# A change to a kernel

A Trainium2 kernel in raw Bass. Each change is traced through the code before it is run; then its result is given, and at the end why.

## The inputs

From the reference program:

~~~python
D_MODEL = 1024
BATCH = 1
SEQ = 512
DEPTH = 2
CHUNK = 64
N_META = 16
META_PAD = CHUNK - N_META
N_A_LAYERS = DEPTH // 2
N_B_LAYERS = DEPTH - N_A_LAYERS
ROPE_THETA = 10000.0
NORM_EPS = 1e-6
NEG_INF = -1e30
RET_HEADS = 4
RET_QK_DIM = D_MODEL // RET_HEADS
RET_V_DIM = 2 * RET_QK_DIM
RET_QK_WIDTH = RET_HEADS * RET_QK_DIM
RET_VAL_WIDTH = RET_HEADS * RET_V_DIM
RET_IN_WIDTH = 2 * RET_QK_WIDTH + 2 * RET_VAL_WIDTH
SWA_HEAD_DIM = 64
SWA_Q_HEADS = D_MODEL // SWA_HEAD_DIM
SWA_KV_HEADS = 4
SWA_GROUP = SWA_Q_HEADS // SWA_KV_HEADS
SWA_WINDOW = 128
WINDOW_CHUNKS = SWA_WINDOW // CHUNK
KV_WIDTH = SWA_KV_HEADS * SWA_HEAD_DIM
N_GROUPS = 4
EXPERTS_PER_GROUP = 4
N_EXPERTS = N_GROUPS * EXPERTS_PER_GROUP
EXPERT_FF = 256
TOP_K_INNER = 2
kernel_name = "yoco_retention_swa_sink_hier_moe"
_drawn_inputs = setup_inputs
def setup_inputs(seed: int = 0) -> dict:
    key = jax.random.key(seed)
    ks = jax.random.split(key, 24)
    f32 = jnp.float32
    def nrm(k, shape, fan_in):
        return jax.random.normal(k, shape, f32) * (fan_in ** -0.5)
    def gain(k, shape):
        return 1.0 + 0.02 * jax.random.normal(k, shape, f32)
    return {
        "x": jax.random.normal(ks[0], (BATCH, SEQ, D_MODEL), f32),
        "meta_tokens": jax.random.normal(ks[1], (N_META, D_MODEL), f32),
        "ret_norm": gain(ks[2], (N_A_LAYERS, D_MODEL)),
        "ret_w_in": nrm(ks[3], (N_A_LAYERS, D_MODEL, RET_IN_WIDTH), D_MODEL),
        "ret_w_out": nrm(ks[4], (N_A_LAYERS, RET_VAL_WIDTH, D_MODEL), RET_VAL_WIDTH),
        "kv_norm": gain(ks[5], (D_MODEL,)),
        "kv_w": nrm(ks[6], (D_MODEL, 2 * KV_WIDTH), D_MODEL),
        "kv_b": 0.02 * jax.random.normal(ks[7], (2 * KV_WIDTH,), f32),
        "swa_norm": gain(ks[8], (N_B_LAYERS, D_MODEL)),
        "swa_w_q": nrm(ks[9], (N_B_LAYERS, D_MODEL, SWA_Q_HEADS * SWA_HEAD_DIM), D_MODEL),
        "swa_b_q": 0.02 * jax.random.normal(ks[10], (N_B_LAYERS, SWA_Q_HEADS * SWA_HEAD_DIM), f32),
        "swa_sinks": 0.5 * jax.random.normal(ks[11], (N_B_LAYERS, SWA_Q_HEADS), f32),
        "swa_w_o": nrm(ks[12], (N_B_LAYERS, SWA_Q_HEADS * SWA_HEAD_DIM, D_MODEL), SWA_Q_HEADS * SWA_HEAD_DIM),
        "swa_b_o": 0.02 * jax.random.normal(ks[13], (N_B_LAYERS, D_MODEL), f32),
        "moe_norm": gain(ks[14], (DEPTH, D_MODEL)),
        "moe_w_group": nrm(ks[15], (DEPTH, D_MODEL, N_GROUPS), D_MODEL),
        "moe_w_router": nrm(ks[16], (DEPTH, D_MODEL, N_EXPERTS), D_MODEL),
        "moe_w_gate": nrm(ks[17], (DEPTH, N_EXPERTS, D_MODEL, EXPERT_FF), D_MODEL),
        "moe_w_up": nrm(ks[18], (DEPTH, N_EXPERTS, D_MODEL, EXPERT_FF), D_MODEL),
        "moe_w_down": nrm(ks[19], (DEPTH, N_EXPERTS, EXPERT_FF, D_MODEL), EXPERT_FF),
        "final_norm": gain(ks[20], (D_MODEL,)),
    }
def setup_inputs(seed=0):
    import zlib
    import numpy as np
    out = dict(_drawn_inputs(seed))
    spreads = {}
    factors = {'kv_norm': 6.954,
     'swa_norm': 7.414,
     'swa_b_q': 5.684,
     'swa_sinks': 8.0,
     'final_norm': 8.7,
     'kv_b': 3.83,
     'swa_b_o': 8.0}
    for name, (base, spread) in spreads.items():
        noise = np.random.default_rng([zlib.crc32(name.encode()), seed]).standard_normal(out[name].shape)
        drawn = base * np.exp(spread * noise) if base else spread * noise
        out[name] = __import__('jax').numpy.asarray(drawn.astype(out[name].dtype))
    for name, factor in factors.items():
        out[name] = (out[name] * factor).astype(out[name].dtype)
    return out
~~~

## The kernel

This version passes the check below. Parts that the changes do not touch are left out, as marked.

~~~python
import numpy as np
from contextlib import ExitStack
import concourse.bass as bass
from concourse import mybir
D = 1024
KT = D // 128
SEQ, N_META, CHUNK = 512, 16, 64
POS = N_META + SEQ
NT = SEQ // 128
META = NT
HALF = POS // 2
HEADS, QK, VD = 4, 256, 512
KV_HEADS, HD = 4, 64
GROUPS, PER_GROUP = 4, 4
# ... lines 15 to 30 stand in the diff
    f = np.float32
    c = np.zeros((128, NCONST), f)
    c[:, C_ID:C_ID + 128] = np.eye(128)
    c[:, C_ONE:C_ONE + 128] = 1.0
# ... lines 35 to 44 stand in the diff
    c[:, C_EPS] = EPS
    r = np.zeros((128, NRT), f)
    inv = (f(10000.0) ** (-np.arange(128, dtype=f) / f(128))).astype(f)
    ang = np.arange(POS, dtype=f)[None, :] * inv[:, None]
    r[:, 0:POS], r[:, POS:2 * POS] = np.cos(ang), np.sin(ang)
    lg = np.log1p(-np.exp2(-5.0 - np.arange(HEADS)))
# ... lines 51 to 73 left out
        self.full, self.free = full, free
        self.total = [0] * 8
        self.at = {}
    def phase(self, order, rounds=1):
# ... lines 78 to 83 left out
        self.total = [self.total[k] + rounds * per[k] for k in range(8)]
# ... lines 85 to 87 left out
    def wait_free(self, eng, name, i=0):
# ... lines 89 to 91 left out
    def wait_full(self, eng, name, i=0):
        b, n, per = self.at[name]
        eng.wait_ge(self.full[b], i * per + (n + 1))
    def wait_read(self, eng, name, i=0):
        b, n, per = self.at[name]
        eng.wait_ge(self.free[b], i * per + (n + 1))
class Steps:
    def __init__(self, eng, sem):
        self.eng, self.sem, self.n, self.i, self.per, self.off = eng, sem, 0, None, 0, 0
    def rounds(self, i, per):
        self.i, self.per, self.off = i, per, 0
    def end(self, rounds):
        assert self.off == self.per, (self.off, self.per)
        self.n, self.i = self.n + rounds * self.per, None
    def count(self):
# ... lines 107 to 118 left out
def build(nc, a, out):
    F, I, R = mybir.dt.float32, mybir.dt.int32, mybir.dt.float32r
    ALU, ACT, AX = mybir.AluOpType, mybir.ActivationFunctionType, mybir.AxisListType
    X = AX.X
    ctx = ExitStack()
    with ctx:
        def sem(name):
            return ctx.enter_context(nc.semaphore(name))
        def sb(name, shape, dt=F):
            return ctx.enter_context(nc.sbuf_tensor(name, shape, dt))
        def col0(t):
            return 0 if t == META else N_META + 128 * t
        def rows(t):
            return N_META if t == META else 128
        con = sb("con", [128, NCONST])
        ident, ones, mean512, tri = (con[:, c:c + 128] for c in (C_ID, C_ONE, C_512, C_TRI))
        gains = sb("gains", [128, 5, KT])
        G_RET, G_KV, G_SWA, G_MOE = 0, 1, 2, (3, 4)
# ... lines 137 to 143 stand in the diff
        shared = (("ring", [128, RING, KT * 512]),
                  ("xT", [128, KT, POS]),
                  ("arena", [128, ARENA]))
        with ExitStack() as first:
            ring, xT, arena = (first.enter_context(nc.sbuf_tensor(n, shape, F)) for n, shape in shared)
# ... lines 149 to 167 left out
        cv = Carve()
        ret_xn = cv(5, D)
        cv.at = 0
# ... lines 171 to 177 left out
        VALUES = cv.at
# ... lines 179 to 190 left out
        def pieces(chunk):
            return chunk.rearrange("p (m k c) -> p m k c", m=4, c=128)
        w_raw = [pieces(ring[:, n]) for n in range(2)]
# ... lines 194 to 211 stand in the diff
        xTk = cv(KT, POS)
        kT2 = cv(4, POS)
# ... lines 214 to 223 left out
        wo_b = arena[:, 5 * D:5 * D + KT * 512].rearrange("p (k n) -> p k n", k=KT)
        cv = Carve()
        fo = cv(NT, D)
        fin_g = cv(D)
        slot_rows = nc.dram_tensor("slot_rows", (SLOTS, D), F).ap()
        slot_out = nc.dram_tensor("slot_out", (SLOTS, D), F).ap()
# ... lines 230 to 236 stand in the diff
            "w_hi_made", "w_lo_made", "x_hi_made", "x_lo_made", "y_hi_made", "y_split"))
        o_summed, sq_summed = sem("outputs_summed"), sem("squares_summed")
        s_const, s_zero, s_zeroed, s_rt, s_gains = (sem(n) for n in (
# ... lines 240 to 256 left out
        t_blocks, t_blocks_end = {}, {}
        def moe_plan(l):
            norm_plan(f"m{l}_", MOE_TILES[l])
# ... lines 260 to 268 stand in the diff
        t_norm1 = list(fl.total)
        fl.phase([(f"KV{t}", n) for n, t in enumerate(TILES5)])
# ... lines 271 to 285 left out
        def all_read(eng, totals):
            for b in range(8):
                if totals[b]:
                    eng.wait_ge(free[b], totals[b])
# ... lines 290 to 293 left out
        def sigs(names, tag):
            return {n: sem(f"{n}{tag}") for n in names.split()}
        nrm = {k: sigs("sq_done var_done rstd_done xn_done", k) for k in ("_r", "_m0", "_s", "_m1", "_f")}
# ... lines 297 to 303 stand in the diff
        q_rot, m_ready, p_exp, snk_exp, bo_added = (sem(n) for n in (
            "q_rotated", "max_ready", "p_exp", "sink_exp", "bo_added"))
        wo_b_in = sem("w_o_b_in")
# ... lines 307 to 319 stand in the diff
        def piece_number(z, i, c, m):
            return i * 12 + (12 + 4 * c + m + 1) if z == "r" else 12 * head_of(z, i) + 4 * c + m + 1
        def out_piece_number(n, m):
            return 12 * HEADS + 4 * n + m + 1
        def piece_arrived(eng, z, i, c, m):
            if c == V_C:
                eng.wait_ge(piece_in[1][m], i * 16 + 32 if z == "r" else 16 * head_of(z, i) + 16)
            else:
                late = 16 if c == G_ else 0
                eng.wait_ge(piece_in[0][m], i * 32 + (48 + late) if z == "r" else 32 * head_of(z, i) + 16 + late)
        def out_piece_arrived(eng, n, m):
            eng.wait_ge(piece_in[1 - n % 2][m], 16 * ((HEADS if n % 2 == 0 else 2 * HEADS) + n // 2 + 1))
        def out_chunk_used(eng, n):
            if n % 2:
                fl.wait_full(eng, f"W{n // 2}_4")
            else:
                eng.wait_ge(wo_used, n // 2 + 1)
        def flat(ap):
            return ap.rearrange("p a b -> p (a b)")
        def view(at, *shape):
            v = small[:, at:at + int(np.prod(shape))]
            if len(shape) == 1:
                return v
# ... lines 343 to 349 stand in the diff
         BASE, SL, SF) = ends[:-1]
# ... lines 351 to 369 stand in the diff
                per = fl.at[f"O{m}r"][2]
                eng.wait_ge(free[b], n * per + (at + 1))
        def head_pair(p):
            return (4 * (p // 2) + p % 2, 4 * (p // 2) + p % 2 + 2)
        def masks(l):
# ... lines 375 to 382 stand in the diff
                sp.dma_start(w_raw[slot][:, m].rearrange("p k c -> p (k c)"), src).then_inc(piece_in[slot][m], 16)
# ... lines 384 to 386 left out
            def head(z, i):
                w = a["w_ret"][1:HEADS]
                for m, last in enumerate(("Q1", "Q2", "K1", "K2")):
                    fl.wait_full(sp, last + z, i)
                    piece(0, m, w[bass.ds(i, 1), G_, m].rearrange("a p c -> p (a c)") if z == "r" else
                          a["w_ret"][head_of(z, i), G_, m])
                fl.wait_full(sp, "V4" + z, i)
# ... lines 394 to 396 left out
                for m in range(4):
                    fl.wait_full(sp, f"G{m}{z}", i)
# ... lines 399 to 404 left out
            for n in (2, 3):
# ... lines 406 to 467 stand in the diff
                sp.dma_start(out[0, 128 * t:128 * t + 128, :], fo[:, t, :]).then_inc(s_out, 16)
            sp.wait_ge(s_out, 16 * NT)
        @block.tensor
        def _(pe):
            mm = nc.tensor.matmul
# ... lines 473 to 568 left out
            for hf in range(2):
                groups = [(f"W{hf}_01", (0, 1)), (f"W{hf}_23", (2, 3)), (f"W{hf}_4", (META,))]
                for c in range(2):
# ... lines 572 to 574 left out
                    for name, tiles in groups:
# ... lines 576 to 578 left out
                        for g, t in enumerate(tiles):
                            at = slice(col0(t), col0(t) + rows(t))
# ... lines 581 to 592 left out
            def experts(l):
# ... lines 594 to 602 left out
                last.then_inc(full[0], 1)
                n = EXPERTS * (5 - l)
                pe.wait_ge(m["mask_ready"], 1)
# ... lines 606 to 683 stand in the diff
            for n, t in enumerate(TILES5):
                b, r = fl.bank(f"KT{t}"), rows(t)
# ... lines 686 to 689 left out
                last.then_inc(full[b], 1)
# ... lines 691 to 699 left out
            for t in range(NT):
# ... lines 701 to 716 left out
                def weigh(p):
                    fl.wait_read(pe, f"PT{t}_{p}")
                    for g in range(2):
                        hd = 2 * p + g
                        dst = ps[:, 6 + hd // 8, 64 * (hd % 8):64 * (hd % 8) + 64]
# ... lines 722 to 748 left out
                last.then_inc(full[2], 1)
                fl.wait_free(pe, f"WO{t}")
# ... lines 751 to 759 stand in the diff
                last.then_inc(full[4], 1)
# ... lines 761 to 763 left out
        def _(act):
# ... lines 765 to 789 left out
            def square_outputs(z, i):
                fl.wait_read(act, "MU" + z, i)
                nc.scalar.activation(flat(sq), flat(o_fm), ACT.Square).then_inc(squared, 1)
            def deviation(z, i):
                b = fl.bank("VAR" + z)
                fl.wait_full(act, "VAR" + z, i)
                nc.scalar.activation(halves(rs), pair(b), ACT.Sqrt, bias=con[:, C_EPS:C_EPS + 1]).then_inc(free[b], 1)
            def head(z, i):
                def copy_outputs(m):
                    b = fl.bank(f"O{m}{z}")
# ... lines 800 to 807 stand in the diff
                    fl.wait_full(act, last + z, i)
# ... lines 809 to 812 left out
                for name, t, n in (("V01", 0, 2), ("V23", 2, 2)):
                    b = fl.bank(name + z)
                    fl.wait_full(act, name + z, i)
                    nc.scalar.activation(v_tm[:, t:t + n, :], ps[:, b:b + 2, :], ACT.Copy).then_inc(free[b], 1)
# ... lines 817 to 859 left out
            def experts(l, ready):
                m = mo[l]
                squares(MOE_TILES[l], nrm[f"_m{l}"], moe_junk[l], ready)
                act.wait_ge(m["eg_in"], 1)
# ... lines 864 to 903 stand in the diff
            experts(0, after_retention)
            squares(TILES5, nrm["_s"], next_junk, lambda t: act.wait_ge(mo[0]["gath_used"], TILES5.index(t) + 1))
            for n, t in enumerate(TILES5):
                b, r = fl.bank(f"KT{t}"), rows(t)
                fl.wait_full(act, f"KT{t}")
                nc.scalar.activation(kT2[:, :, col0(t):col0(t) + r],
                                     ps[:, b, :].rearrange("p (j c) -> p j c", j=4)[:, :, 0:r], ACT.Copy)\
                    .then_inc(free[b], 1)
            def q_out(t):
                fl.wait_full(act, f"QT{t}")
                nc.scalar.activation(flat(qT1), flat(ps[:, 0:2, :]), ACT.Copy).then_inc(free[0], 1)
# ... lines 915 to 933 left out
        def _(dve):
# ... lines 935 to 944 left out
            def gained(dst, b, g, gain, c0, r):
                src = ps[:, b + g, :].rearrange("p (k c) -> p k c", k=4)[:, :, 0:r]
                return V_.tensor_tensor(dst[:, 4 * g:4 * g + 4, c0:c0 + r], src,
                                        gains[:, gain, 4 * g:4 * g + 4].unsqueeze(2).to_broadcast([128, 4, r]), ALU.mult)
# ... lines 949 to 982 left out
            def gated(z, i):
# ... lines 984 to 989 left out
                dst = yT[:, bass.ds(i * 4, 4), :] if z == "r" else yT[:, 4 * before[z]:4 * before[z] + 4, :]
# ... lines 991 to 1069 left out
            def experts(l):
# ... lines 1071 to 1087 left out
                def v(at, *shape):
                    return view(at, *shape)
# ... lines 1090 to 1128 left out
                before = v(PRE, 6, 16)
                step(V_.memset(before[:, 0, :], 0.0))
# ... lines 1131 to 1139 stand in the diff
                step(V_.tensor_tensor(v(BASE, 16), v(INCL, 16), v(NB, 16), ALU.subtract))
                step(V_.tensor_tensor(v(BASE, 16), v(BASE, 16), con[:, C_OVER:C_OVER + 16], ALU.add))
                step(V_.tensor_scalar(v(BASE, 16), v(BASE, 16), float(BLK), None, ALU.mult))
                sl, over = v(SL, nt, 16), v(OV, nt, 16)
                V_.tensor_tensor(sl, ps[:, 2, 0:16 * nt].rearrange("p (t e) -> p t e", e=16), before[:, 0:nt, :],
                                 ALU.add).then_inc(free[2], 1)
# ... lines 1146 to 1149 left out
                step(V_.tensor_tensor(sl, sl, over, ALU.add))
                for n, at in enumerate((MA, MB)):
# ... lines 1152 to 1199 stand in the diff
                    step(V_.scalar_tensor_tensor(h[0:r, t, :], gat[0:r, t, 0, :], v(W1, nt)[0:r, t:t + 1],
                                                 h[0:r, t, :], ALU.mult, ALU.add))
                    V_.scalar_tensor_tensor(h[0:r, t, :], gat[0:r, t, 1, :], v(W2, nt)[0:r, t:t + 1],
                                            h[0:r, t, :], ALU.mult, ALU.add).then_inc(m["gath_used"], 1)
# ... lines 1204 to 1322 left out
        def _(pool):
            G = nc.gpsimd
# ... lines 1325 to 1349 left out
            def experts(l):
# ... lines 1351 to 1353 left out
                if l == 0:
                    pool.wait_ge(s_zeroed, 32 * HEADS)
                for t in tiles:
                    r = rows(t)
# ... lines 1358 to 1365 stand in the diff
                        G.indirect_dma_start(gat[0:r, t, c, :], None, slot_out,
                                             bass.IndirectOffsetOnAxis(slot_i[0:r, c, t:t + 1], 0))\
# ... lines 1368 to 1371 left out
            for t in range(NT):
                pool.wait_ge(nrm["_s"]["xn_done"], t + 2)
                G.tensor_tensor(h[:, t, :], h[:, t, :], bo, ALU.add).then_inc(bo_added, 1)
            G.memset(flat(VX), 0.0).then_inc(VX_zero, 1)
# ... lines 1376 to 1394 left out
def _layout(i):
# ... lines 1396 to 1401 left out
        heads.append(np.stack([_pieces(x) for x in (qk, *vg)]))
# ... lines 1403 to 1407 left out
    gu = np.concatenate([i["moe_w_gate"], i["moe_w_up"]], axis=3)
# ... lines 1409 to 1428 left out
~~~

## The check

Each version is built for the chip and then run in the instruction-level simulator with its race detector on. The run must end, and the outputs must be finite and agree with the reference within bounds. A version can fail by a data race, a semaphore race, a deadlock, NaN or inf, wrong values, a read of memory that it has not written, or a refusal by the build. The simulator fills memory that was never written with NaN and refuses most reads of bytes that still belong to an earlier tile. The race detector takes semaphore waits and drains, with what follows from them, as order. Queue order serves between TensorE's matmuls and transposes, except in the row-tile case below; on another engine it does not order a compute instruction's write after an earlier compute instruction's read, whatever the distance. It also counts as data races, when nothing orders them, two engines on one PSUM bank and 32-partition quadrant, reads included; two matmuls from different row tiles of one tiling mode into one bank and quadrant; and two Pool instructions in which different Q7 cores both read or both write the same 16 partitions, the cores being counted from each operand's start partition. A wait on an engine's compute instruction covers its earlier compute instructions. Most reads of SBUF or PSUM bytes last written under another tensor's name are refused, padding included.

## Change 1, to the kernel above

~~~diff
--- before.py
+++ after.py
@@ -15,16 +15,21 @@
 EXPERTS = GROUPS * PER_GROUP
 FF = 256
 EPS = 1e-6
-BLK = 128
+BLK = 64
 RING = 3
-def blocks_needed(tokens):
-    return EXPERTS + (2 * tokens - 1) // BLK
-NBLK = [blocks_needed(POS), blocks_needed(SEQ)]
-MAXBLK = max(NBLK)
-SLOTS = MAXBLK * BLK
+SLOTS_W = 4
+def most_overflow(tokens):
+    return max(m + min(m * ((tokens - BLK - 1) // BLK), (2 * tokens - (BLK + 1) * m) // BLK)
+               for m in range(1, EXPERTS + 1) if (BLK + 1) * m <= 2 * tokens)
+OVER = most_overflow(POS)
+THRESH = (POS - 1) // BLK
+ROUNDS = (EXPERTS + OVER) // 2
+SLOTS = 2 * ROUNDS * BLK
+assert (EXPERTS + OVER) % 2 == 0 and ROUNDS % 2 == 0 and most_overflow(SEQ) <= OVER
 C_ID, C_ONE, C_512, C_TRI = 0, 128, 256, 384
-C_REV, C_THR, C_BLK, C_VALID, C_NH, C_EPS, C_FIRST, C_OVER = 512, 516, 521, 545, 550, 555, 556, 572
-NCONST = 588
+C_REV, C_THR, C_VALID, C_NH, C_EPS, C_FIRST, C_OVER, C_BLK, C_CAP, C_ROW = (
+    512, 516, 524, 529, 534, 535, 551, 567, 583, 584)
+NCONST = 586
 NRT = 2 * POS + HEADS * POS
 NST = 5 * 32 * 3 + 512
 def tables():
@@ -35,10 +40,13 @@
     c[:, C_512:C_512 + 128] = 1.0 / VD
     c[:, C_TRI:C_TRI + 128] = np.arange(128)[:, None] < np.arange(128)[None, :]
     c[:, C_REV:C_REV + 4] = [4, 3, 2, 1]
-    c[:, C_THR:C_THR + 4] = np.arange(1, 5) * BLK
+    c[:, C_THR:C_THR + THRESH] = np.arange(1, THRESH + 1) * BLK
     c[:, C_FIRST:C_FIRST + EXPERTS] = np.arange(EXPERTS) * BLK
     c[:, C_OVER:C_OVER + EXPERTS] = EXPERTS - 1 - np.arange(EXPERTS)
-    c[:, C_BLK:C_BLK + MAXBLK] = np.arange(MAXBLK)
+    c[:, C_BLK:C_BLK + OVER] = np.arange(OVER)
+    c[:, C_CAP] = EXPERTS
+    c[0, C_CAP] = EXPERTS - 1
+    c[:, C_ROW] = np.arange(128)
     c[:, C_VALID:C_VALID + 5] = 1.0
     c[N_META:, C_VALID + META] = 0.0
     c[:, C_NH:C_NH + 5] = -0.5
@@ -137,7 +145,7 @@
         wr = sb("wr", [128, 2, KT, 20])
         h = sb("h", [128, 5, D])
         ss, var, rstd = sb("ss", [128, 5]), sb("var", [128, 5]), sb("rstd", [128, 5])
-        eb_i = sb("eb_i", [1, 2, MAXBLK - EXPERTS], I)
+        w_row = sb("w_row", [128, 2, OVER], I)
         slot_i = sb("slot_i", [128, 2, 5], I)
         ps = ctx.enter_context(nc.psum_tensor("ps", [128, 8, 512], F))
         ARENA = 29440
@@ -194,18 +202,20 @@
         w_lo = [pieces(ring_r[:, n]) for n in range(2)]
         w_hi = [pieces(ring_r[:, 2]), pieces(w_hi_b[:, :])]
         cv = Carve()
-        down = cv(RING, 2, D)
-        xg = cv(RING, D)
-        xgT = cv(RING, KT, 128)
-        yo = cv(RING, D)
-        moe_junk = [arena[:, VALUES + KT * 512:VALUES + KT * 512 + D], arena[:, cv.at:cv.at + D]]
+        down = cv(SLOTS_W, 2, D)
+        gu_3 = cv(KT * 512)
+        xg = cv(2, D)
+        xgT = cv(2, KT, 128)
+        yo = cv(2, D)
+        th, hid1, hid = cv(2, FF), cv(FF), cv(2, FF)
+        hidT = cv(2, 128)
+        lg = cv(5, 20)
+        small = cv(1300)
+        next_junk = cv(D)
+        moe_junk = [arena[:, VALUES + KT * 512:VALUES + KT * 512 + D], arena[:, 15360:15360 + D]]
         cv.at = 5 * D + KT * POS
         gat = cv(5, 2, D)
-        next_junk = arena[:, cv.at:cv.at + D]
-        th, hid1, hid = cv(RING, FF), cv(FF), cv(RING, FF)
-        hidT = cv(2, 128)
-        lg = cv(5, 20)
-        small = cv(2200)
+        cv.at = 23932
         xn = cv(5, D)
         cv = Carve()
         xn1 = cv(5, D)
@@ -230,7 +240,7 @@
         full = [sem(f"bank_full{b}") for b in range(8)]
         free = [sem(f"bank_free{b}") for b in range(8)]
         fl = Fills(full, free)
-        w_in = [sem(f"weights_in{s}") for s in range(RING)]
+        kv_in, o_in, q_in = sem("w_kv_in"), sem("w_o_in"), [sem(f"w_q_in{c}") for c in range(2)]
         x_in = [sem(f"x_in_{t}") for t in range(5)]
         piece_in = [[sem(f"w_piece_in{n}_{m}") for m in range(4)] for n in range(2)]
         hi_made, lo_made, x_hi_made, x_lo_made, y_hi_made, y_split = (sem(n) for n in (
@@ -260,9 +270,9 @@
             fl.phase([(f"LG{l}", 0), (f"RK{l}", 2)])
             t_blocks[l] = list(fl.total)
             for b in (0, 5, 6, 7):
-                fl.total[b] += NBLK[l]
-            for b in (2, 3, 4):
-                fl.total[b] += len(range(b - 2, NBLK[l], RING))
+                fl.total[b] += ROUNDS
+            for b in (2, 3):
+                fl.total[b] += ROUNDS // 2
             t_blocks_end[l] = list(fl.total)
         moe_plan(0)
         norm_plan("n1_", TILES5)
@@ -297,7 +307,8 @@
         q_ready, k_ready, gt_done, squared, y_ready, wo_used = (sem(n) for n in (
             "q_ready", "k_ready", "gate_tanh_done", "squared", "y_ready", "w_out_used"))
         mo = [sigs("eg_in eg_out d_in d_out mask_ready eb_ready slot_ready scattered "
-                   "tanh_done y_out0 y_out1 y_out2 x_in0 x_in1 x_in2 down_in0 down_in1 down_in2 "
+                   "tanh_done y_out0 y_out1 x_in0 x_in1 down_in0 down_in1 down_in2 down_in3 "
+                   "gu_in0 gu_in1 gu_in2 gu_in3 "
                    "gathered0 gathered1 gathered2 gathered3 gathered4 gath_used", f"_{l}") for l in range(2)]
         s_swat, kr_ready, V_ready, VX_zero, VX_ready = (sem(n) for n in (
             "swa_tables_in", "k_rotated", "V_ready", "VX_zeroed", "VX_ready"))
@@ -307,13 +318,13 @@
         fin_done, s_out, fin_in = sem("final_done"), sem("out_stored"), sem("final_gain_in")
         dsem = {k: sem(f"dve_steps_{k}") for k in ("retention", "attention")}
         dsem_m = [sem(f"dve_steps_moe{l}") for l in range(2)]
-        N_M = [0, NBLK[0] + 4]
-        N_KV = NBLK[0]
-        N_Q, N_O = N_KV + 1, N_KV + 3
-        def w_at(n):
-            return ring[:, n % RING].rearrange("p (k c) -> p k c", k=KT)
-        def w_wait(eng, n, i=0):
-            eng.wait_ge(w_in[n % RING], i * 16 + 16 * (n // RING + 1))
+        def gu(k):
+            return gu_3 if k % SLOTS_W == 3 else ring[:, (k + 1) % RING if k % SLOTS_W < 2 else 0]
+        def by_row(w):
+            return w.rearrange("p (k c) -> p k c", k=KT)
+        w_kv, w_q, w_o = by_row(ring[:, 0]), [by_row(ring[:, 1 + c]) for c in range(2)], by_row(ring[:, 0])
+        def in_slot(k):
+            return 16 * (k // SLOTS_W + 1)
         QK_, V_C, G_ = 0, 1, 2
         def head_of(z, i):
             return {"a": 0, "r": i + 1, "s": HEADS - 1}[z]
@@ -343,7 +354,7 @@
             names = "abc"[:len(shape)]
             return v.rearrange(f"p ({' '.join(names)}) -> p {' '.join(names)}", **dict(zip(names[1:], shape[1:])))
         sizes = dict(MASK=80, OV=80, T1=5, TOP=5, EQ=20, OHG=20, EG=20, G44=80, SEL=20, M1=5, M2=5, OH1=20, OH2=20, DX=5,
-                     MA=80, MB=80, W1=5, W2=5, PRE=96, C5=80, NB=16, Z16=16, INCL=16, EB=16 * MAXBLK, EBS=MAXBLK,
+                     MA=80, MB=80, W1=5, W2=5, PRE=96, C5=16 * THRESH, NB=16, Z16=16, INCL=16, EB=16 * OVER, EBS=OVER,
                      BASE=16, SL=80, SF=10)
         ends = np.cumsum([0] + list(sizes.values())).tolist()
         (_, OV, T1, TOP, EQ, OHG, EG, G44, SEL, M1, M2, OH1, OH2, DX, MA, MB, W1, W2, PRE, C5, NB, Z16, INCL, EB, EBS,
@@ -351,19 +362,15 @@
         block = ctx.enter_context(nc.Block())
         B_ROWS, B_HID, B_YA, B_YB = 0, 5, 6, 7
         def gu_bank(k):
-            return 2 + k % RING
-        def block_count(l, b, k, i):
-            if b in (2, 3, 4):
-                return i + (t_blocks[l][b] + k // RING + 1)
-            return i * RING + (t_blocks[l][b] + k + 1)
-        def block_full(eng, l, b, k, i=0):
-            eng.wait_ge(full[b], block_count(l, b, k, i))
-        def block_read(eng, l, b, k, i=0):
-            eng.wait_ge(free[b], block_count(l, b, k, i))
-        def stage(k, i, unit=16):
-            return i * unit + unit * (k // RING + 1)
-        def block_index(k, i):
-            return slice(k, k + 1) if isinstance(i, int) else bass.ds(i * RING + k, 1)
+            return 2 + k % 2
+        def round_count(l, b, k):
+            return t_blocks[l][b] + (k // 2 if b in (2, 3) else k) + 1
+        def round_full(eng, l, b, k):
+            eng.wait_ge(full[b], round_count(l, b, k))
+        def round_read(eng, l, b, k):
+            eng.wait_ge(free[b], round_count(l, b, k))
+        def in_pair(k):
+            return 16 * (k // 2 + 1)
         def outputs_read(eng, n):
             for m in range(4):
                 b, at, _ = fl.at[f"O{m}a"]
@@ -375,8 +382,6 @@
             return view(0, EXPERTS * 5)
         @block.sync
         def _(sp):
-            def chunk(n, src):
-                sp.dma_start(ring[:, n % RING], src).then_inc(w_in[n % RING], 16)
             for t in range(NT):
                 sp.dma_start(h[:, t, :], a["x"][0, 128 * t:128 * t + 128, :]).then_inc(x_in[t], 16)
             def piece(slot, m, src):
@@ -406,62 +411,59 @@
                 out_chunk_used(sp, n - 2)
                 for m in range(4):
                     piece(1 - n % 2, m, a["w_ret_out"][n, m])
+            def gate_up_weights(l, k):
+                sp.dma_start(gu(k), a["w_gu"][l, k]).then_inc(mo[l][f"gu_in{k % SLOTS_W}"], 16)
+            def down_weights(l, k):
+                sp.dma_start(flat(down[:, k % SLOTS_W]), a["w_down"][l, k])\
+                    .then_inc(mo[l][f"down_in{k % SLOTS_W}"], 16)
             def first_weights(l, readers):
-                for k, used in readers:
+                for k, used in enumerate(readers):
                     used()
-                    chunk(N_M[l] + k, a["w_gu"][l, k])
-                for k in range(RING):
-                    sp.dma_start(flat(down[:, k]), a["w_down"][l, k]).then_inc(mo[l][f"down_in{k}"], 16)
+                    gate_up_weights(l, k)
+                    if k == 2:
+                        down_weights(l, 0)
+                        down_weights(l, 1)
+                down_weights(l, 2)
+                down_weights(l, 3)
             def experts(l):
                 m = mo[l]
-                gu_d, dn_d = a["w_gu"][l], a["w_down"][l]
-                x_blocks = slot_rows.rearrange("(b p) c -> b p c", p=BLK)
-                def load_rows(k, i):
-                    sp.dma_start(xg[:, k % RING, :], x_blocks[block_index(k, i)].rearrange("a p c -> p (a c)"))\
-                        .then_inc(m[f"x_in{k % RING}"], 16)
-                def load_block(k, i):
-                    if k < EXPERTS:
-                        e = block_index(k, i)
-                    else:
-                        e = sp.value_load(eb_i[0:1, l, k - EXPERTS:k - EXPERTS + 1], min_val=0, max_val=EXPERTS - 1)
-                        e = bass.ds(e, 1)
-                    block_full(sp, l, B_ROWS, k - RING, i)
-                    load_rows(k, i)
-                    block_full(sp, l, gu_bank(k), k - RING, i)
-                    chunk(N_M[l] + k, gu_d[e].rearrange("a p c -> p (a c)"))
-                    block_full(sp, l, B_YB, k - RING, i)
-                    sp.dma_start(flat(down[:, k % RING]), dn_d[e].rearrange("a p c -> p (a c)"))\
-                        .then_inc(m[f"down_in{k % RING}"], 16)
+                x_rounds = slot_rows.rearrange("(b p) c -> b p c", p=2 * BLK)
+                def load_rows(k):
+                    sp.dma_start(xg[:, k % 2, :], x_rounds[k]).then_inc(m[f"x_in{k % 2}"], 16)
                 sp.wait_ge(m["scattered"], 16 * 2 * (5 - l))
-                for k in range(RING):
-                    load_rows(k, 0)
-                rounds = EXPERTS // RING - 1
-                with sp.Fori(0, rounds) as i:
-                    for k in range(RING, 2 * RING):
-                        load_block(k, i)
-                sp.wait_ge(m["eb_ready"], 1)
-                for k in range(RING * (rounds + 1), NBLK[l]):
-                    load_block(k, 0)
-            first_weights(0, ((1, lambda: out_chunk_used(sp, 2)), (2, lambda: None),
-                              (0, lambda: out_chunk_used(sp, 3))))
+                for k in range(2):
+                    load_rows(k)
+                for k in range(2, ROUNDS):
+                    round_full(sp, l, B_ROWS, k - 2)
+                    load_rows(k)
+                    if 2 * k >= EXPERTS:
+                        continue
+                    round_full(sp, l, gu_bank(k), k - 2)
+                    for g in range(2):
+                        gate_up_weights(l, 2 * k + g)
+                    round_full(sp, l, B_YB, k - 2)
+                    for g in range(2):
+                        down_weights(l, 2 * k + g)
+            first_weights(0, (lambda: out_chunk_used(sp, 2), lambda: None,
+                              lambda: out_chunk_used(sp, 3), lambda: None))
             experts(0)
             sp.wait_ge(mo[0]["gath_used"], 5)
-            chunk(N_KV, a["w_kv"][0])
+            sp.dma_start(ring[:, 0], a["w_kv"][0]).then_inc(kv_in, 16)
             for dst, src in ((stab, a["t_swa"]), (sink_b, a["swa_sinks"][0].partition_broadcast(128)),
                              (kvb, a["kv_b"].partition_broadcast(128)),
                              (qb, a["swa_b_q"][0].partition_broadcast(128)),
                              (bo, a["swa_b_o"][0].partition_broadcast(128))):
                 sp.dma_start(dst, src).then_inc(s_swat, 16)
-            chunk(N_Q, a["w_q"][0])
-            chunk(N_Q + 1, a["w_q"][1])
+            for c in range(2):
+                sp.dma_start(ring[:, 1 + c], a["w_q"][c]).then_inc(q_in[c], 16)
             fl.wait_full(sp, f"KV{TILES5[-1]}")
-            chunk(N_O, a["w_o"][0])
+            sp.dma_start(ring[:, 0], a["w_o"][0]).then_inc(o_in, 16)
             sp.dma_start(flat(wo_b), a["w_o"][1]).then_inc(wo_b_in, 16)
-            first_weights(1, ((0, lambda: fl.wait_full(sp, f"Qa{NT - 1}")), (1, lambda: fl.wait_full(sp, f"Qb{NT - 1}")),
-                              (2, lambda: fl.wait_full(sp, f"WO{NT - 1}"))))
+            first_weights(1, (lambda: fl.wait_full(sp, f"Qa{NT - 1}"), lambda: fl.wait_full(sp, f"Qb{NT - 1}"),
+                              lambda: fl.wait_full(sp, f"WO{NT - 1}"), lambda: None))
             experts(1)
-            for j in range(RING):
-                sp.wait_ge(mo[1][f"y_out{j}"], 16 * (len(range(j, NBLK[1], RING)) + 1))
+            for j in range(2):
+                sp.wait_ge(mo[1][f"y_out{j}"], in_pair(ROUNDS - 1))
             sp.dma_start(fin_g, a["final_norm"].partition_broadcast(128)).then_inc(fin_in, 16)
             for t in range(NT):
                 sp.wait_ge(fin_done, t + 1)
@@ -606,78 +608,77 @@
                 mm(ps[:, 2, 0:n], tri, masks(l)[:, 0:n], start=True, stop=True)
                 mm(ps[:, 2, 128:128 + n], ones, masks(l)[:, 0:n], start=True, stop=True).then_inc(full[2], 1)
                 all_read(pe, t_blocks[l])
-                def rows_to_features(k, i):
-                    pe.wait_ge(m[f"x_in{k % RING}"], stage(k, i))
+                def rows_to_features(k):
+                    pe.wait_ge(m[f"x_in{k % 2}"], in_pair(k))
                     if k:
-                        block_read(pe, l, B_ROWS, k - 1, i)
+                        round_read(pe, l, B_ROWS, k - 1)
                     for c in range(KT):
                         last = nc.tensor.transpose(ps[:, c // 4, 128 * (c % 4):128 * (c % 4) + 128],
-                                                   xg[:, k % RING, 128 * c:128 * c + 128], ident)
+                                                   xg[:, k % 2, 128 * c:128 * c + 128], ident)
                     last.then_inc(full[B_ROWS], 1)
-                def gate_up(k, i):
+                def gate_up(k):
                     b = gu_bank(k)
-                    w_wait(pe, N_M[l] + k, i)
-                    block_read(pe, l, B_ROWS, k, i)
-                    if k >= RING:
-                        block_read(pe, l, b, k - RING, i)
+                    for g in range(2):
+                        pe.wait_ge(m[f"gu_in{(2 * k + g) % SLOTS_W}"], in_slot(2 * k + g))
+                    round_read(pe, l, B_ROWS, k)
+                    if k >= 2:
+                        round_read(pe, l, b, k - 2)
                     for c in range(KT):
-                        last = mm(ps[:, b, :], xgT[:, k % RING, c, :], w_at(N_M[l] + k)[:, c, :],
-                                  start=(c == 0), stop=(c == KT - 1))
+                        for g in range(2):
+                            half = slice(BLK * g, BLK * g + BLK)
+                            last = mm(ps[half, b, :], xgT[:, k % 2, c, half], by_row(gu(2 * k + g))[:, c, :],
+                                      start=(c == 0), stop=(c == KT - 1))
                     last.then_inc(full[b], 1)
-                def hidden_to_features(k, i):
-                    block_read(pe, l, gu_bank(k), k, i)
+                def hidden_to_features(k):
+                    round_read(pe, l, gu_bank(k), k)
                     for c in range(2):
                         last = nc.tensor.transpose(ps[:, B_HID, 128 * c:128 * c + 128],
-                                                   hid[:, k % RING, 128 * c:128 * c + 128], ident)
+                                                   hid[:, k % 2, 128 * c:128 * c + 128], ident)
                     last.then_inc(full[B_HID], 1)
-                def down_project(k, i):
-                    pe.wait_ge(m[f"down_in{k % RING}"], stage(k, i))
-                    block_read(pe, l, B_HID, k, i)
-                    for half, b in enumerate((B_YA, B_YB)):
+                def down_project(k):
+                    for g in range(2):
+                        pe.wait_ge(m[f"down_in{(2 * k + g) % SLOTS_W}"], in_slot(2 * k + g))
+                    round_read(pe, l, B_HID, k)
+                    for n, b in enumerate((B_YA, B_YB)):
                         if k:
-                            block_read(pe, l, b, k - 1, i)
+                            round_read(pe, l, b, k - 1)
                         for c in range(2):
-                            last = mm(ps[:, b, :], hidT[:, c, :], down[:, k % RING, c, 512 * half:512 * half + 512],
-                                      start=(c == 0), stop=(c == 1))
+                            for g in range(2):
+                                half = slice(BLK * g, BLK * g + BLK)
+                                last = mm(ps[half, b, :], hidT[:, c, half],
+                                          down[:, (2 * k + g) % SLOTS_W, c, 512 * n:512 * n + 512],
+                                          start=(c == 0), stop=(c == 1))
                         last.then_inc(full[b], 1)
-                def block_step(k, i):
-                    gate_up(k, i)
-                    hidden_to_features(k - 1, i)
-                    if k + 1 < NBLK[l]:
-                        rows_to_features(k + 1, i)
-                    down_project(k - 1, i)
-                rows_to_features(0, 0)
-                gate_up(0, 0)
-                rows_to_features(1, 0)
-                for k in range(1, RING):
-                    block_step(k, 0)
-                rounds = (NBLK[l] - 1 - RING) // RING
-                with pe.Fori(0, rounds) as i:
-                    for k in range(RING, 2 * RING):
-                        block_step(k, i)
-                for k in range(RING * (1 + rounds), NBLK[l]):
-                    block_step(k, 0)
-                hidden_to_features(NBLK[l] - 1, 0)
-                down_project(NBLK[l] - 1, 0)
+                rows_to_features(0)
+                gate_up(0)
+                rows_to_features(1)
+                for k in range(1, ROUNDS):
+                    gate_up(k)
+                    hidden_to_features(k - 1)
+                    if k + 1 < ROUNDS:
+                        rows_to_features(k + 1)
+                    down_project(k - 1)
+                hidden_to_features(ROUNDS - 1)
+                down_project(ROUNDS - 1)
             experts(0)
             all_read(pe, t_blocks_end[0])
             transposed("n1_", TILES5, xn1, nrm["_s"])
-            w_wait(pe, N_KV)
+            pe.wait_ge(kv_in, 16)
             all_read(pe, t_norm1)
             for t in TILES5:
                 b = fl.bank(f"KV{t}")
                 fl.wait_free(pe, f"KV{t}")
                 for k in range(KT):
-                    last = mm(ps[0:rows(t), b, :], xTk[:, k, col0(t):col0(t) + rows(t)], w_at(N_KV)[:, k, :],
+                    last = mm(ps[0:rows(t), b, :], xTk[:, k, col0(t):col0(t) + rows(t)], w_kv[:, k, :],
                               start=(k == 0), stop=(k == KT - 1))
                 last.then_inc(full[b], 1)
             def project_q(t):
                 for c, name in enumerate((f"Qa{t}", f"Qb{t}")):
                     b = fl.bank(name)
-                    w_wait(pe, N_Q + c)
+                    pe.wait_ge(q_in[c], 16)
                     fl.wait_free(pe, name)
                     for k in range(KT):
-                        last = mm(ps[:, b, :], xT[:, k, col0(t):col0(t) + 128], w_at(N_Q + c)[:, k, :],
+                        last = mm(ps[:, b, :], xT[:, k, col0(t):col0(t) + 128], w_q[c][:, k, :],
                                   start=(k == 0), stop=(k == KT - 1))
                     last.then_inc(full[b], 1)
             project_q(0)
@@ -751,9 +752,9 @@
                 if t + 1 < NT:
                     fl.wait_read(pe, f"Qb{t + 1}")
                 fl.wait_read(pe, f"OT{t}")
-                w_wait(pe, N_O)
+                pe.wait_ge(o_in, 16)
                 pe.wait_ge(wo_b_in, 16)
-                for c, w in enumerate((w_at(N_O), wo_b)):
+                for c, w in enumerate((w_o, wo_b)):
                     for k in range(KT):
                         last = mm(ps[:, 4 + c, :], oT1[:, k, :], w[:, k, :],
                                   start=(k == 0), stop=(k == KT - 1))
@@ -800,8 +801,8 @@
                     fl.wait_full(act, f"O{m}{z}", i)
                     nc.scalar.activation(halves(o_fm[:, m, :]), pair(b), ACT.Copy).then_inc(free[b], 1)
                 def clear_slots(j):
-                    n = MAXBLK // (2 * HEADS)
-                    dst = slot_rows.rearrange("(h j b p) c -> h j p b c", j=2, b=n, p=BLK)
+                    n = SLOTS // (2 * HEADS * 128)
+                    dst = slot_rows.rearrange("(h j b p) c -> h j p b c", j=2, b=n, p=128)
                     dst = dst[1:][bass.ds(i, 1), j].rearrange("a p b c -> p (a b) c") if z == "r" else dst[head_of(z, i), j]
                     act.dma_start(dst, zero.unsqueeze(1).to_broadcast([128, n, D])).then_inc(s_zeroed, 16)
                 for m, last in enumerate(("Q1", "Q2", "K1", "K2")):
@@ -864,40 +865,33 @@
                 nc.scalar.activation(view(EG, 5 - l, 4), view(EG, 5 - l, 4), ACT.Exp).then_inc(m["eg_out"], 1)
                 act.wait_ge(m["d_in"], 1)
                 nc.scalar.activation(view(DX, 5 - l), view(DX, 5 - l), ACT.Exp).then_inc(m["d_out"], 1)
-                def tanh_of(k, i):
+                def tanh_of(k):
                     b = gu_bank(k)
-                    block_full(act, l, b, k, i)
-                    if k >= RING:
-                        block_read(act, l, b, k - RING, i)
-                    nc.scalar.activation(th[:, k % RING, :], ps[:, b, 0:FF], ACT.Tanh, scale=0.5)\
+                    round_full(act, l, b, k)
+                    if k >= 2:
+                        round_read(act, l, b, k - 2)
+                    nc.scalar.activation(th[:, k % 2, :], ps[:, b, 0:FF], ACT.Tanh, scale=0.5)\
                         .then_inc(m["tanh_done"], 1)
-                def hidden_of(k, i):
-                    block_full(act, l, B_HID, k, i)
+                def hidden_of(k):
+                    round_full(act, l, B_HID, k)
                     nc.scalar.activation(flat(hidT), ps[:, B_HID, 0:FF], ACT.Copy).then_inc(free[B_HID], 1)
-                def results_of(k, i):
-                    j = k % RING
-                    block_full(act, l, B_YA, k, i)
-                    act.wait_ge(m[f"y_out{j}"], stage(k, i))
+                def results_of(k):
+                    j = k % 2
+                    round_full(act, l, B_YA, k)
+                    if k >= 2:
+                        act.wait_ge(m[f"y_out{j}"], in_pair(k - 2))
                     nc.scalar.activation(yo[:, j, 0:512], ps[:, B_YA, :], ACT.Copy).then_inc(free[B_YA], 1)
-                    block_read(act, l, B_YA, k, i)
-                    block_read(act, l, B_YB, k, i)
-                    act.dma_start(slot_out.rearrange("(b p) c -> b p c", p=BLK)[block_index(k, i)]
-                                  .rearrange("a p c -> p (a c)"), yo[:, j, :]).then_inc(m[f"y_out{j}"], 16)
-                tanh_of(0, 0)
-                def block_step(k, i):
-                    hidden_of(k - 1, i)
-                    tanh_of(k, i)
-                    results_of(k - 1, i)
-                for k in range(1, RING):
-                    block_step(k, 0)
-                rounds = NBLK[l] // RING - 1
-                with act.Fori(0, rounds) as i:
-                    for k in range(RING, 2 * RING):
-                        block_step(k, i)
-                for k in range(RING * (1 + rounds), NBLK[l]):
-                    block_step(k, 0)
-                hidden_of(NBLK[l] - 1, 0)
-                results_of(NBLK[l] - 1, 0)
+                    round_read(act, l, B_YA, k)
+                    round_read(act, l, B_YB, k)
+                    act.dma_start(slot_out.rearrange("(b p) c -> b p c", p=2 * BLK)[k], yo[:, j, :])\
+                        .then_inc(m[f"y_out{j}"], 16)
+                tanh_of(0)
+                for k in range(1, ROUNDS):
+                    hidden_of(k - 1)
+                    tanh_of(k)
+                    results_of(k - 1)
+                hidden_of(ROUNDS - 1)
+                results_of(ROUNDS - 1)
             def after_retention(t):
                 for hf in range(2):
                     fl.wait_read(act, f"W{hf}_4" if t == META else f"W{hf}_{'01' if t < 2 else '23'}")
@@ -1131,9 +1125,10 @@
                 for t in range(nt):
                     step(V_.tensor_tensor(before[:, t + 1, :], ps[:, 2, 128 + 16 * t:144 + 16 * t], before[:, t, :], ALU.add))
                 count = before[:, nt, :]
-                step(V_.tensor_tensor(v(C5, 16, 4), count.unsqueeze(2).to_broadcast([128, 16, 4]),
-                                      con[:, C_THR:C_THR + 4].unsqueeze(1).to_broadcast([128, 16, 4]), ALU.is_gt))
-                step(V_.tensor_reduce(v(NB, 16), v(C5, 16, 4), X, ALU.add))
+                step(V_.tensor_tensor(v(C5, 16, THRESH), count.unsqueeze(2).to_broadcast([128, 16, THRESH]),
+                                      con[:, C_THR:C_THR + THRESH].unsqueeze(1).to_broadcast([128, 16, THRESH]),
+                                      ALU.is_gt))
+                step(V_.tensor_reduce(v(NB, 16), v(C5, 16, THRESH), X, ALU.add))
                 step(V_.memset(v(Z16, 16), 0.0))
                 step(V_.tensor_tensor_scan(v(INCL, 16), v(NB, 16), v(Z16, 16), 0.0, ALU.add, ALU.add))
                 first = con[:, C_FIRST:C_FIRST + 16].unsqueeze(1).to_broadcast([128, nt, 16])
@@ -1152,48 +1147,39 @@
                     step(V_.tensor_tensor(v(at, nt, 16), v(at, nt, 16), sl, ALU.mult))
                     step(V_.tensor_reduce(v(SF, 2, 5)[:, n, 0:nt], v(at, nt, 16), X, ALU.add))
                 V_.tensor_copy(slot_i[:, :, 0:nt], v(SF, 2, 5)[:, :, 0:nt]).then_inc(m["slot_ready"], 1)
-                no = NBLK[l] - EXPERTS
-                eb = v(EB, no, 16)[0:1]
-                step(V_.tensor_tensor(eb, v(INCL, 16)[0:1].unsqueeze(1).to_broadcast([1, no, 16]),
-                                      con[0:1, C_BLK:C_BLK + no].unsqueeze(2).to_broadcast([1, no, 16]), ALU.is_le))
-                step(V_.tensor_reduce(v(EBS, no)[0:1], eb, X, ALU.add))
-                V_.tensor_scalar(eb_i[0:1, l, 0:no], v(EBS, no)[0:1], float(EXPERTS - 1), None, ALU.min)\
+                eb, ebs = v(EB, OVER, 16), v(EBS, OVER)
+                step(V_.tensor_tensor(eb, v(INCL, 16).unsqueeze(1).to_broadcast([128, OVER, 16]),
+                                      con[:, C_BLK:C_BLK + OVER].unsqueeze(2).to_broadcast([128, OVER, 16]), ALU.is_le))
+                step(V_.tensor_reduce(ebs, eb, X, ALU.add))
+                step(V_.tensor_scalar(ebs, ebs, con[:, C_CAP:C_CAP + 1], 128.0, ALU.min, ALU.mult))
+                V_.tensor_scalar(w_row[:, l, :], ebs, con[:, C_ROW:C_ROW + 1], float(128 * EXPERTS * l), ALU.add, ALU.add)\
                     .then_inc(m["eb_ready"], 1)
-                def widen(k, i):
-                    block_full(dve, l, B_ROWS, k, i)
+                def widen(k):
+                    round_full(dve, l, B_ROWS, k)
                     for g in range(2):
-                        last = gained(xgT[:, k % RING], 0, g, G_MOE[l], 0, BLK)
+                        last = gained(xgT[:, k % 2], 0, g, G_MOE[l], 0, 2 * BLK)
                     last.then_inc(free[B_ROWS], 1)
-                def hidden(k, i):
-                    b, j = gu_bank(k), k % RING
-                    dve.wait_ge(m["tanh_done"], i * RING + (k + 1))
+                def hidden(k):
+                    b, j = gu_bank(k), k % 2
+                    dve.wait_ge(m["tanh_done"], k + 1)
                     step(V_.scalar_tensor_tensor(hid1, th[:, j, :], 1.0, ps[:, b, 0:FF], ALU.add, ALU.mult))
                     V_.scalar_tensor_tensor(hid[:, j, :], hid1, 0.5, ps[:, b, FF:2 * FF], ALU.mult, ALU.mult)\
                         .then_inc(free[b], 1)
-                def results_of(k, i):
-                    j = k % RING
-                    block_full(dve, l, B_YB, k, i)
-                    dve.wait_ge(m[f"y_out{j}"], stage(k, i))
+                def results_of(k):
+                    j = k % 2
+                    round_full(dve, l, B_YB, k)
+                    if k >= 2:
+                        dve.wait_ge(m[f"y_out{j}"], in_pair(k - 2))
                     V_.tensor_copy(yo[:, j, 512:1024], ps[:, B_YB, :]).then_inc(free[B_YB], 1)
-                for j in range(RING):
-                    V_.memset(v(Z16, 16)[:, j:j + 1], 0.0).then_inc(m[f"y_out{j}"], 16)
-                widen(0, 0)
-                widen(1, 0)
-                hidden(0, 0)
-                rounds = (NBLK[l] - 2) // RING
-                with dve.Fori(0, rounds) as i:
-                    step.rounds(i, RING)
-                    for k in range(1, 1 + RING):
-                        widen(k + 1, i)
-                        hidden(k, i)
-                        results_of(k - 1, i)
-                step.end(rounds)
-                for k in range(1 + RING * rounds, NBLK[l]):
-                    if k + 1 < NBLK[l]:
-                        widen(k + 1, 0)
-                    hidden(k, 0)
-                    results_of(k - 1, 0)
-                results_of(NBLK[l] - 1, 0)
+                widen(0)
+                widen(1)
+                hidden(0)
+                for k in range(1, ROUNDS):
+                    if k + 1 < ROUNDS:
+                        widen(k + 1)
+                    hidden(k)
+                    results_of(k - 1)
+                results_of(ROUNDS - 1)
                 def combine(t):
                     r, n = rows(t), tiles.index(t)
                     dve.wait_ge(m[f"gathered{t}"], 32)
@@ -1358,8 +1344,20 @@
                     for c in range(2):
                         G.indirect_dma_start(slot_rows, bass.IndirectOffsetOnAxis(slot_i[0:r, c, t:t + 1], 0),
                                              xn[0:r, t, :], None).then_inc(m["scattered"], 16)
-                for j in range(RING):
-                    pool.wait_ge(m[f"y_out{j}"], 16 * (len(range(j, NBLK[l], RING)) + 1))
+                pool.wait_ge(m["eb_ready"], 1)
+                def spilled(w, dst, k):
+                    return G.indirect_dma_start(dst, None, w.rearrange("l e p c -> (l e p) c"),
+                                                bass.IndirectOffsetOnAxis(w_row[:, l, k - EXPERTS:k - EXPERTS + 1], 0),
+                                                bounds_check=128 * EXPERTS * (l + 1) - 1, oob_is_err=False)
+                for k in range(EXPERTS // 2, ROUNDS):
+                    round_full(pool, l, gu_bank(k), k - 2)
+                    for n in (2 * k, 2 * k + 1):
+                        spilled(a["w_gu"], gu(n), n).then_inc(m[f"gu_in{n % SLOTS_W}"], 16)
+                    round_full(pool, l, B_YB, k - 2)
+                    for n in (2 * k, 2 * k + 1):
+                        spilled(a["w_down"], flat(down[:, n % SLOTS_W]), n).then_inc(m[f"down_in{n % SLOTS_W}"], 16)
+                for j in range(2):
+                    pool.wait_ge(m[f"y_out{j}"], in_pair(ROUNDS - 1))
                 for t in TILES5[l:]:
                     r = rows(t)
                     for c in range(2):
~~~

### Trace

1. Hunks in order.
- Constants: `BLK = 64`, `SLOTS_W = 4`, `OVER`, `THRESH`, `ROUNDS`, `SLOTS`, and the columns of `con`.
- `tables`: `C_THR`, `C_BLK`, `C_CAP`, `C_ROW`.
- `eb_i` becomes `w_row`, [128, 2, OVER] int32.
- Arena: `down` gets 4 slots, `gu_3` is new, `xg/xgT/yo/th/hid` get 2 slots, and `lg`, `small`, `next_junk` move.
- Semaphores: `w_in` gives way to `kv_in`, `o_in`, `q_in`, `gu_in0..3`, `down_in3`.
- Bank totals: 0, 5, 6, 7 get `ROUNDS`; 2 and 3 get half.
- SP, PE, ACT and DVE loops are unrolled over rounds of two 64-row blocks. `clear_slots` changes.
- Pool gains indirect weight loads into `gu(n)` and `down`.

2. Constants. For 528 tokens, m=1 gives 1+7=8. m=2 gives 2+min(14,14)=16, and m=3 gives 3+13=16. m=8 gives 8+8=16, and m=16 gives 16+0. So OVER=16, ROUNDS=16, SLOTS=2048 and THRESH=527//64=8. For 512 tokens, m=3 gives 3+12=15 and nothing exceeds 16. The assert holds. Columns: THR 516..523, VALID 524..528, NH 529..533, EPS 534, FIRST 535..550, OVER 551..566, BLK 567..582, CAP 583, ROW 584, all under 586.

3. Slot arithmetic. `BASE` is (exclusive overflow + 15 - e)*64. An overflowing rank r ≥ 64 added to e*64 lands at (15+excl)*64+r, inside block 16+excl or, from r = 128 on, a later one. The lines that form `over` are left out. A count of 528 exceeds all 8 thresholds, giving 8 extra blocks, as ceil(528/64)-1 demands.

4. Overflow weights. `ebs` counts experts with INCL <= j. A used block yields e, hence row 128e+p+2048l. An unused block yields 16: partition 0 is capped at 15 and stays in range, while the others give 2048(l+1)+p, beyond `bounds_check=128 * EXPERTS * (l + 1) - 1`. Those rows are skipped. Does PE then read unwritten memory? Slots 0..3 were fully filled by blocks 0..15, so stale finite weights remain under the same tensor names, and the resulting slots have no token. Largest row numbers are exact in fp32.

5. DRAM. `clear_slots` has n=2048//1024=2, so 4 heads*2*2*128=2048 rows are zeroed by 8 DMAs, matching `32 * HEADS`=128. `x_rounds` and `slot_out` split into 16 blocks of 128 rows.

6. Arena in floats. down 0..8192, gu_3 ..12288, xg ..14336, xgT ..16384, yo ..18432, th ..18944, hid1 ..19200, hid ..19712, hidT ..19968, lg ..20068, small ..21368, next_junk ..22392. xn stays at 23932..29052 of 29440. The fields of `small` sum to 1205, under 1300.

7. `gat` is 9344..19584, over gu_3, xg, xgT, yo, th, hid1 and most of hid. Is the gather ordered? Pool waits `y_out{j}` for `in_pair(15)`=128; each j has 8 stores, rounds 14 and 15 last. Those stores follow both PSUM copies, which follow down_project(15), and hence all readers. `combine` reads W1/W2 in `small`, disjoint from `gat` and from `next_junk`.

8. Early weight loads. In layer 0, gu slots are ring 1 after chunk 2, ring 2, then ring 0 after `out_chunk_used(sp, 3)`. gu_3 and all downs follow that wait. It covers PE's readers of the arena. Whether `moe_junk[0]` at VALUES+4096, or the zero source, lies below 12288 depends on left-out lines. In layer 1 the same loads follow WO3's full, after which `wo_b` (5120..9216) and kT2 (9344..11456) have no PE reader left.

9. `next_junk` at 21368 is written by ACT while SP may load the attention tables after `gath_used` 5. The placement of `stab`, `qb` and `bo` is left out, so a clash is neither shown nor excluded.

10. Slot reuse, gate/up. Round 2 reuses slots 0,1: SP waits `round_full` of bank 2 for round 0. Round 7 loads 14,15 after round 5. Pool round 8 loads 16,17 after gate_up(6), which itself waited `gu_in0` ≥ in_slot(12)=64. Block 16 raises it to 80, what gate_up(8) waits for. The last, block 28, gives 128. SP's and Pool's increments therefore cannot mix. The down slots do likewise with B_YB; down_project(6) waited `down_in0` ≥ 64. The Trainium skill forbids no handover of a semaphore between queue kinds once the counts are separated.

11. Progress. PE's iteration 7 is gate_up(7), hidden(6), rows(8), down(6), and none needs block 16. Pool's wait on gate_up(6) is met by then, its down wait on down(6) next, and gate_up(8) follows. DVE's `eb_ready` comes before its rounds, and Pool's scatters need `slot_ready` and, in layer 0, `s_zeroed`. No cycle appears. Round 15 needs gate_up(13) and down(13), both issued earlier.

12. PSUM. gate_up writes `ps[half, b, :]`, partitions 0..63 and 64..127. Each `start` clears only its own quadrants, as the Trainium skill's PSUM page has it, so the interleaved groups do not destroy each other. Both use K=128, so no differing row tiles arise; distinct column tiles may share a bank. Starts 0 and 64 are legal column positions. The increment sits on the last matmul, and the TensorE page has matmuls complete in program order.

13. Two-slot reuse. xgT: widen(k+1) overwrites gate_up(k-1)'s operand; full of rows(k+1) comes after gate_up(k) on PE. th: tanh_of(k) waits free of k-2. hid and hid1: hidden(k) waits tanh k+1, and ACT had first waited B_HID full k-1, which needs hidden(k-1) finished and transpose k-2 done. For k=15 there is no widen, yet this chain still closes. hidT: the B_HID full of k follows down(k-1). Bank 5: transpose k follows down(k-1), which waited free of k-1.

14. yo: both writers wait `y_out{j}` ≥ `in_pair(k-2)`; k=2 needs 16, the first store. The removed memset increments go together with the removed +1 in the final waits. ACT's store waits free[B_YA] and free[B_YB] of round k.

15. Totals. free[2] and free[3] gain 8 each and banks 0, 5, 6, 7 gain 16, as `t_blocks_end` says; bank 4 is untouched. The kv chunk, the two q chunks and the first o chunk each have their own semaphore at 16, loaded into ring 0, ring 1 and 2, and ring 0 again as PE reads them. `by_row` gives [128, 8, 512] for ring slots and gu_3 alike.

16. DVE scalars: `con[:, C_CAP]` pointer with an immediate 128.0, then the ROW pointer; all start at partition 0. Each dependent op follows a `step`. `w_row` is read by Pool after `eb_ready`.

17. Weighing. No printed line yields a fault. The riskiest new access is Pool's `spilled` write into ring, gu_3 and down, closed by `round_full(pool, l, gu_bank(k), k - 2)` and the B_YB wait. What stays open are the moved arena ranges against left-out layouts. The forecast is a pass.

Verdict before the run: it passes the check (chance of passing: 71 in 100).

### Result

The version failed with a data race.

~~~text
RaceCondition: Single-core race (core 0)
READ(ring) without proper synchronization with prior op WRITE(ring) that updates gu_in1_0 to 32, but this READ only waited on gu_in1_0 >= 16. The prior op is SDMA packets on HWDGE queue of SP (qSPDynamicHW) engines 0,1,2,3,4,5,6,7,8,9,10,11,12,13,14,15 (#80 on engine 0).
Prior Instruction I-221 :  SP DMACopy out=[dt.float32@ring_set:[[12288, 128], [1, 4096]]] in=[dt.float32@in_w_gu_set+2621440:[[4096, 128], [1, 4096]]] queue=qSPDynamicHW mode=Copy oob_is_err=True cce_op=AluOpType.bypass single_packet=False ant_dge_precooked=True  update:S[gu_in1_0]+=16
Current Instruction I-2882 :  PE Matmult wait:S[bank_free0]>=29 out=[dt.float32@ps_set+1536:[[4096, 64], [1, 512]]] in=[dt.float32@ring_set:[[12288, 128], [1, 512]], dt.float32@arena_set+15360:[[29440, 128], [1, 64]]] start_tensor_calc=True stop_tensor_calc=False tile_size=(128, 64) tile_position=(0, 0) 
~~~

## Trying a fix

The read waits for `bank_free0` >= 29 and writes bank 3 (+1536) from `xgT` slot 1 (arena+15360): gate_up(1), block 2, which lies in `ring[:, 0]`. The earlier write is block 5 of `w_gu` (2621440 = 5 * 524288), also at ring offset 0, raising `gu_in1_0` to 32. In `gu`, the index `(k + 1) % RING` uses the whole block number: k=1 gives slot 2, k=5 gives 0, k=4 gives 2. Semaphores and waits count slots by `k % SLOTS_W`. SP loads round 2 after gate_up(0) only, so block 5 can overwrite block 2 under gate_up(1). The change's new `gu` set this off. A repair can give each residue one fixed buffer. SP, PE and Pool all take the address from `gu`, so mending it serves all three; `down` already uses the residue.

~~~diff
--- before.py
+++ after.py
@@ -320,5 +320,5 @@
         dsem_m = [sem(f"dve_steps_moe{l}") for l in range(2)]
         def gu(k):
-            return gu_3 if k % SLOTS_W == 3 else ring[:, (k + 1) % RING if k % SLOTS_W < 2 else 0]
+            return gu_3 if k % SLOTS_W == 3 else ring[:, (k % SLOTS_W + 1) % RING]
         def by_row(w):
             return w.rearrange("p (k c) -> p k c", k=KT)
~~~

Residues 0, 1, 2, 3 now map to ring 1, ring 2, ring 0 and `gu_3` in every round. Even rounds use the first two and odd rounds the others, so the wait for gate_up(k-2) covers every reader of the overwritten pair. The first four loads keep their places and no count or space total moves. The remaining risk is a fault hidden so far: the moved arena ranges against left-out layouts, or Pool's indirect loads. A pass is more likely than not. Chance of passing: 72 in 100.

The patched version stopped with an error in the simulator.

~~~text
RuntimeError: Attempt to update semaphore #189 gu_in0_0 in software dma but it must start at 0 and instead its value is 64
~~~

### A second try, on top of the first

The race on `ring` is gone; a fault that it hid now shows. The message says that a software DMA may only raise a semaphore that starts at 0, and `gu_in0_0` is 64. SP's loads of blocks 0, 4, 8 and 12 leave 64 there; then Pool's `spilled` for block 16 raises the same semaphore. Trace step 10 counted this 64 and took the handover as safe. All four `gu_in` and, in the same way, all four `down_in` are shared. Pool needs semaphores of its own. One per round parity serves each queue kind: both loads of a round raise it, 32 in all, and the load for round k+2 starts only after round k's matmuls, which waited for the whole count. Four names per kind still suffice, so the semaphore total stays unchanged.

~~~diff
--- before.py
+++ after.py
@@ -308,6 +308,6 @@
             "q_ready", "k_ready", "gate_tanh_done", "squared", "y_ready", "w_out_used"))
         mo = [sigs("eg_in eg_out d_in d_out mask_ready eb_ready slot_ready scattered "
-                   "tanh_done y_out0 y_out1 x_in0 x_in1 down_in0 down_in1 down_in2 down_in3 "
-                   "gu_in0 gu_in1 gu_in2 gu_in3 "
+                   "tanh_done y_out0 y_out1 x_in0 x_in1 down_in0 down_in1 down_over0 down_over1 "
+                   "gu_in0 gu_in1 gu_over0 gu_over1 "
                    "gathered0 gathered1 gathered2 gathered3 gathered4 gath_used", f"_{l}") for l in range(2)]
         s_swat, kr_ready, V_ready, VX_zero, VX_ready = (sem(n) for n in (
@@ -324,6 +324,8 @@
             return w.rearrange("p (k c) -> p k c", k=KT)
         w_kv, w_q, w_o = by_row(ring[:, 0]), [by_row(ring[:, 1 + c]) for c in range(2)], by_row(ring[:, 0])
-        def in_slot(k):
-            return 16 * (k // SLOTS_W + 1)
+        def weights_sem(l, kind, n):
+            return mo[l][f"{kind}_{'in' if n < EXPERTS else 'over'}{n // 2 % 2}"]
+        def weights_wait(eng, l, kind, k):
+            eng.wait_ge(weights_sem(l, kind, 2 * k), 32 * (k % (EXPERTS // 2) // 2 + 1))
         QK_, V_C, G_ = 0, 1, 2
         def head_of(z, i):
@@ -413,8 +415,8 @@
                     piece(1 - n % 2, m, a["w_ret_out"][n, m])
             def gate_up_weights(l, k):
-                sp.dma_start(gu(k), a["w_gu"][l, k]).then_inc(mo[l][f"gu_in{k % SLOTS_W}"], 16)
+                sp.dma_start(gu(k), a["w_gu"][l, k]).then_inc(weights_sem(l, "gu", k), 16)
             def down_weights(l, k):
                 sp.dma_start(flat(down[:, k % SLOTS_W]), a["w_down"][l, k])\
-                    .then_inc(mo[l][f"down_in{k % SLOTS_W}"], 16)
+                    .then_inc(weights_sem(l, "down", k), 16)
             def first_weights(l, readers):
                 for k, used in enumerate(readers):
@@ -619,6 +621,5 @@
                 def gate_up(k):
                     b = gu_bank(k)
-                    for g in range(2):
-                        pe.wait_ge(m[f"gu_in{(2 * k + g) % SLOTS_W}"], in_slot(2 * k + g))
+                    weights_wait(pe, l, "gu", k)
                     round_read(pe, l, B_ROWS, k)
                     if k >= 2:
@@ -637,6 +638,5 @@
                     last.then_inc(full[B_HID], 1)
                 def down_project(k):
-                    for g in range(2):
-                        pe.wait_ge(m[f"down_in{(2 * k + g) % SLOTS_W}"], in_slot(2 * k + g))
+                    weights_wait(pe, l, "down", k)
                     round_read(pe, l, B_HID, k)
                     for n, b in enumerate((B_YA, B_YB)):
@@ -1353,8 +1353,8 @@
                     round_full(pool, l, gu_bank(k), k - 2)
                     for n in (2 * k, 2 * k + 1):
-                        spilled(a["w_gu"], gu(n), n).then_inc(m[f"gu_in{n % SLOTS_W}"], 16)
+                        spilled(a["w_gu"], gu(n), n).then_inc(weights_sem(l, "gu", n), 16)
                     round_full(pool, l, B_YB, k - 2)
                     for n in (2 * k, 2 * k + 1):
-                        spilled(a["w_down"], flat(down[:, n % SLOTS_W]), n).then_inc(m[f"down_in{n % SLOTS_W}"], 16)
+                        spilled(a["w_down"], flat(down[:, n % SLOTS_W]), n).then_inc(weights_sem(l, "down", n), 16)
                 for j in range(2):
                     pool.wait_ge(m[f"y_out{j}"], in_pair(ROUNDS - 1))
~~~

Pool's first increment now meets a zero semaphore. Rounds 0, 2, 4, 6 wait for 32, 64, 96, 128 on the `in` semaphore, and rounds 8, 10, 12, 14 for the same on `over`; odd rounds alike. Both loads of a pair are counted and none of a later pair can start earlier. Round 6 had passed before round 8 is loaded, so buffers stay ordered. The run had already reached Pool's first spill in layer 0; layer 1's arena overlaps remain the main risk. Chance of passing: 76 in 100.

The patched version passed the check.

The run confirms both patches together: block addresses no longer clash, and Pool's first weight load meets a zero semaphore in each layer. The result is a cure. By the code no overlap is given up, since `gate_up` and `down_project` already waited for both loads of a round, and the semaphore total is unchanged. The `down` split was not tested alone, and the patched version was not run on a chip.

## Why change 1 failed

The rule for the first fault: a wait that frees a buffer protects a load only if the load's address is the one whose reader the wait covers. Before the change this held by construction, because `w_at` used `n % RING` and SP's `block_full` wait before the load was for block `k - RING`, which had the same ring slot. The change let `gu` and the semaphores go by different expressions.

The second fault has its own rule. The Trainium skill's DMA page says to dedicate one semaphore to a DMA and that it must be 0 at first DMA use. Separated counts do not meet that for a software DMA which takes over a semaphore already raised by SP's hardware queue. Before the change SP issued every expert weight load, the overflow ones included, so no such semaphore changed hands.

A chip would be harmed by the first fault (not run). By the code, block 5 may overwrite block 2's weights before or during the matmuls that need them. DMA and TensorE are ordered only by the waits written.

The trace in hindsight. Step 10 went wrong twice. "Round 2 reuses slots 0,1" treats k % 4 as the buffer; that is true of the semaphore, not of `gu`. Step 8 had worked out ring 1, 2, 0 and `gu_3` for blocks 0 to 3, and this was carried to every later block without evaluating the expression. Block 6 goes to ring 0 as well: loaded after gate_up(1), it meets block 5, which gate_up(2) may still be reading.

Step 17's "No printed line yields a fault" is false, since the printed line of `gu` holds one. The step is wrong for the same reason where it calls Pool's `spilled` write into ring closed by the `round_full` wait: block 17 goes to ring 0, where block 14 lies, and that wait proves only that gate_up(6) has finished, not gate_up(7).

Step 10 also says that the skill forbids no handover of a semaphore between queue kinds. The DMA page's rule on the first DMA use, applied to Pool's software DMA as the simulator's message does, rules this one out, for `down_in` as for `gu_in`; the first try's run stopped on `gu_in0_0`. The count of 64 that the step worked out was itself the warning. In the patched version `weights_sem` gives blocks from `EXPERTS` on their own `over` semaphores.

To carry over. When a buffer index and its semaphore index come from separate expressions, evaluate both past the first cycle of slots. In a ring mixed with an extra buffer, check that each block's address equals that of the block whose reader the wait covers. When loads move to Pool's software DMA queue, check that its semaphores are still at 0 when it first raises them.
